# Expert-weight staging in SBUF: nine single-slot pools in a chosen rotation, with the first fetches interleaved and the sync engine's DMAs kept in program order

A Trainium2 kernel in Tile, reviewed for correctness before it was run.

## The reference

~~~python
import jax, jax.numpy as jnp
from jax import lax
import numpy as np
D_MODEL = 1024
BATCH = 1
SEQ = 256
DEPTH = 1
A_HEADS = 8
A_HEAD_DIM = 64
IDX_HEADS = 8
IDX_DIM = 64
TOPK_MAX = 256
B_HEADS = 8
Q_LORA = 384
KV_LORA = 256
QK_NOPE = 64
QK_ROPE = 32
V_DIM = 64
ROPE_THETA = 10000.0
Q_BLOCK = 128
N_EXPERTS = 32
TOP_K = 4
D_FF = 1024
SWIGLU_LIMIT = 7.0
SWIGLU_ALPHA = 1.702
DN_ALPHA = (2 * DEPTH) ** 0.25
DN_BETA = (8 * DEPTH) ** -0.25
LN_EPS = 1e-5
RMS_EPS = 1e-6
A_WIDTH = A_HEADS * A_HEAD_DIM
B_WIDTH = B_HEADS * V_DIM
SPLITS = (A_WIDTH, A_WIDTH, A_WIDTH, IDX_HEADS * IDX_DIM, IDX_DIM, IDX_HEADS,
          Q_LORA, KV_LORA, QK_ROPE, 2 * D_MODEL)
D_IN = sum(SPLITS)
kernel_name = "hybrid_dsa_mla_gated_moe_deepnorm"
def layer_norm(x, g, b):
    xf = x.astype(jnp.float32)
    mu = jnp.mean(xf, axis=-1, keepdims=True)
    var = jnp.mean(jnp.square(xf - mu), axis=-1, keepdims=True)
    return ((xf - mu) * lax.rsqrt(var + LN_EPS) * g + b).astype(x.dtype)
def rms_norm(x, g):
    xf = x.astype(jnp.float32)
    return (xf * lax.rsqrt(jnp.mean(jnp.square(xf), -1, keepdims=True) + RMS_EPS) * g).astype(x.dtype)
def rope(x, positions):
    half = x.shape[-1] // 2
    inv_freq = ROPE_THETA ** (-jnp.arange(half, dtype=jnp.float32) / half)
    ang = positions.astype(jnp.float32)[..., None] * inv_freq
    ang = ang.reshape(ang.shape[:2] + (1,) * (x.ndim - 3) + (half,))
    cos, sin = jnp.cos(ang).astype(x.dtype), jnp.sin(ang).astype(x.dtype)
    x1, x2 = x[..., :half], x[..., half:]
    return jnp.concatenate([x1 * cos - x2 * sin, x1 * sin + x2 * cos], axis=-1)
def sweep_query_blocks(block_fn, seq):
    out = lax.map(block_fn, jnp.arange(seq // Q_BLOCK) * Q_BLOCK)
    out = jnp.moveaxis(out, 0, 1)
    return out.reshape((out.shape[0], seq) + out.shape[3:])
def dsa_attention(q, k, v, q_idx, k_idx, w_idx):
    seq = q.shape[1]
    k_sel = min(TOPK_MAX, seq // 4)
    key_pos = jnp.arange(seq)
    scale = A_HEAD_DIM ** -0.5
    idx_scale = IDX_DIM ** -0.5
    w_scale = IDX_HEADS ** -0.5
    def block(start):
        qb = lax.dynamic_slice_in_dim(q, start, Q_BLOCK, axis=1)
        qib = lax.dynamic_slice_in_dim(q_idx, start, Q_BLOCK, axis=1)
        wb = lax.dynamic_slice_in_dim(w_idx, start, Q_BLOCK, axis=1)
        q_pos = start + jnp.arange(Q_BLOCK)
        causal = key_pos[None, :] <= q_pos[:, None]
        rel = jax.nn.relu(jnp.einsum('bthd,bsd->bths', qib, k_idx).astype(jnp.float32) * idx_scale)
        score = jnp.einsum('bths,bth->bts', rel, wb.astype(jnp.float32) * w_scale)
        score = jnp.where(causal[None], score, -jnp.inf)
        _, sel = lax.top_k(score, k_sel)
        valid = sel <= q_pos[None, :, None]
        k_g = jax.vmap(lambda kb, ib: kb[ib])(k, sel)
        v_g = jax.vmap(lambda vb, ib: vb[ib])(v, sel)
        logits = jnp.einsum('bthd,btkhd->bhtk', qb, k_g).astype(jnp.float32) * scale
        logits = jnp.where(valid[:, None], logits, -jnp.inf)
        p = jax.nn.softmax(logits, axis=-1).astype(v.dtype)
        return jnp.einsum('bhtk,btkhd->bthd', p, v_g)
    return sweep_query_blocks(block, seq)
def mla_attention(q_nope, q_rope, k_nope, k_rope, v):
    seq = q_nope.shape[1]
    key_pos = jnp.arange(seq)
    scale = (QK_NOPE + QK_ROPE) ** -0.5
    def block(start):
        qn = lax.dynamic_slice_in_dim(q_nope, start, Q_BLOCK, axis=1)
        qr = lax.dynamic_slice_in_dim(q_rope, start, Q_BLOCK, axis=1)
        q_pos = start + jnp.arange(Q_BLOCK)
        causal = key_pos[None, :] <= q_pos[:, None]
        logits = (jnp.einsum('bthd,bshd->bhts', qn, k_nope)
                  + jnp.einsum('bthd,bsd->bhts', qr, k_rope)).astype(jnp.float32) * scale
        logits = jnp.where(causal[None, None], logits, -jnp.inf)
        p = jax.nn.softmax(logits, axis=-1).astype(v.dtype)
        return jnp.einsum('bhts,bshd->bthd', p, v)
    return sweep_query_blocks(block, seq)
def routed_experts(h, w_router, b_router, w_up, b_up, w_down, b_down):
    bsz, seq, d = h.shape
    t = h.reshape(-1, d)
    logits = (t @ w_router + b_router).astype(jnp.float32)
    top_vals, top_idx = lax.top_k(logits, TOP_K)
    gates = jax.nn.softmax(top_vals, axis=-1)
    combine = jnp.sum(jax.nn.one_hot(top_idx, N_EXPERTS, dtype=jnp.float32) * gates[..., None], axis=1)
    def expert(acc, p):
        wu, bu, wd, bd, c = p
        a = t @ wu + bu
        g = jnp.minimum(a[:, :D_FF], SWIGLU_LIMIT)
        lin = jnp.clip(a[:, D_FF:], -SWIGLU_LIMIT, SWIGLU_LIMIT)
        y = ((lin + 1.0) * (g * jax.nn.sigmoid(SWIGLU_ALPHA * g))) @ wd + bd
        return acc + c[:, None].astype(t.dtype) * y, None
    acc, _ = lax.scan(expert, jnp.zeros_like(t), (w_up, b_up, w_down, b_down, combine.T))
    return acc.reshape(bsz, seq, d)
def setup_inputs(seed: int = 0) -> dict:
    key = jax.random.key(seed)
    ks = jax.random.split(key, 24)
    f32 = jnp.float32
    L = DEPTH
    def nrm(k, shape, scale):
        return jax.random.normal(k, shape, f32) * scale
    x = nrm(ks[0], (BATCH, SEQ, D_MODEL), 1.0)
    start = jax.random.randint(ks[1], (BATCH, 1), 0, 4096, dtype=jnp.int32)
    positions = start + jnp.arange(SEQ, dtype=jnp.int32)[None, :]
    return {
        "x": x,
        "positions": positions,
        "w_in": nrm(ks[2], (L, D_MODEL, D_IN), D_MODEL ** -0.5),
        "b_gate": nrm(ks[3], (L, 2 * D_MODEL), 0.1),
        "rms_cq": 1.0 + nrm(ks[4], (L, Q_LORA), 0.01),
        "rms_ckv": 1.0 + nrm(ks[5], (L, KV_LORA), 0.01),
        "w_uq": nrm(ks[6], (L, Q_LORA, B_HEADS * (QK_NOPE + QK_ROPE)), Q_LORA ** -0.5),
        "w_ukv": nrm(ks[7], (L, KV_LORA, B_HEADS * (QK_NOPE + V_DIM)), KV_LORA ** -0.5),
        "w_o_a": nrm(ks[8], (L, A_WIDTH, D_MODEL), A_WIDTH ** -0.5),
        "w_o_b": nrm(ks[9], (L, B_WIDTH, D_MODEL), B_WIDTH ** -0.5),
        "w_out": nrm(ks[10], (L, D_MODEL, D_MODEL), D_MODEL ** -0.5 * DN_BETA),
        "ln1_g": 1.0 + nrm(ks[11], (L, D_MODEL), 0.01),
        "ln1_b": nrm(ks[12], (L, D_MODEL), 0.01),
        "w_router": nrm(ks[13], (L, D_MODEL, N_EXPERTS), D_MODEL ** -0.5),
        "b_router": nrm(ks[14], (L, N_EXPERTS), 0.01),
        "w_up": nrm(ks[15], (L, N_EXPERTS, D_MODEL, 2 * D_FF), D_MODEL ** -0.5),
        "b_up": nrm(ks[16], (L, N_EXPERTS, 2 * D_FF), 0.01),
        "w_down": nrm(ks[17], (L, N_EXPERTS, D_FF, D_MODEL), D_FF ** -0.5 * DN_BETA),
        "b_down": nrm(ks[18], (L, N_EXPERTS, D_MODEL), 0.01),
        "ln2_g": 1.0 + nrm(ks[19], (L, D_MODEL), 0.01),
        "ln2_b": nrm(ks[20], (L, D_MODEL), 0.01),
    }
def reference(x, positions, w_in, b_gate, rms_cq, rms_ckv, w_uq, w_ukv, w_o_a, w_o_b,
              w_out, ln1_g, ln1_b, w_router, b_router, w_up, b_up, w_down, b_down,
              ln2_g, ln2_b):
    bsz, seq, _ = x.shape
    offsets = [int(o) for o in np.cumsum(SPLITS)[:-1]]
    for l in range(DEPTH):
        z = x @ w_in[l]
        qa, ka, va, qi, ki, wi, cq, ckv, kr, gates = jnp.split(z, offsets, axis=-1)
        qa = rope(qa.reshape(bsz, seq, A_HEADS, A_HEAD_DIM), positions)
        ka = rope(ka.reshape(bsz, seq, A_HEADS, A_HEAD_DIM), positions)
        va = va.reshape(bsz, seq, A_HEADS, A_HEAD_DIM)
        qi = rope(qi.reshape(bsz, seq, IDX_HEADS, IDX_DIM), positions)
        ki = rope(ki, positions)
        o_a = dsa_attention(qa, ka, va, qi, ki, wi).reshape(bsz, seq, A_WIDTH)
        qb = (rms_norm(cq, rms_cq[l]) @ w_uq[l]).reshape(bsz, seq, B_HEADS, QK_NOPE + QK_ROPE)
        q_nope, q_rope = qb[..., :QK_NOPE], rope(qb[..., QK_NOPE:], positions)
        kv = (rms_norm(ckv, rms_ckv[l]) @ w_ukv[l]).reshape(bsz, seq, B_HEADS, QK_NOPE + V_DIM)
        k_nope, v_b = kv[..., :QK_NOPE], kv[..., QK_NOPE:]
        k_rope = rope(kr, positions)
        o_b = mla_attention(q_nope, q_rope, k_nope, k_rope, v_b).reshape(bsz, seq, B_WIDTH)
        g = jax.nn.sigmoid(gates + b_gate[l]).reshape(bsz, seq, 2, D_MODEL)
        mix = g[:, :, 0] * (o_a @ w_o_a[l]) + g[:, :, 1] * (o_b @ w_o_b[l])
        h = layer_norm(DN_ALPHA * x + mix @ w_out[l], ln1_g[l], ln1_b[l])
        ffn = routed_experts(h, w_router[l], b_router[l], w_up[l], b_up[l], w_down[l], b_down[l])
        x = layer_norm(DN_ALPHA * h + ffn, ln2_g[l], ln2_b[l])
    return x
_drawn_inputs = setup_inputs
def setup_inputs(seed=0):
    import zlib
    import numpy as np
    out = dict(_drawn_inputs(seed))
    spreads = {}
    factors = {'b_gate': 4.568,
     'rms_cq': 8.0,
     'rms_ckv': 8.0,
     'ln1_b': 2.691,
     'b_router': 3.155,
     'b_up': 8.0,
     'b_down': 8.0,
     'ln2_g': 5.675,
     'ln2_b': 5.898}
    for name, (base, spread) in spreads.items():
        noise = np.random.default_rng([zlib.crc32(name.encode()), seed]).standard_normal(out[name].shape)
        drawn = base * np.exp(spread * noise) if base else spread * noise
        out[name] = __import__('jax').numpy.asarray(drawn.astype(out[name].dtype))
    for name, factor in factors.items():
        out[name] = (out[name] * factor).astype(out[name].dtype)
    return out
~~~

## The kernel before

This version passed the check below.

Parts that the change does not touch are left out, as marked.

~~~python
import math
from contextlib import ExitStack, nullcontext
import concourse.bass as bass
import concourse.tile as tile
from concourse import mybir
from concourse.bass import ds
from concourse.masks import make_identity
from concourse._compat import with_exitstack
F32 = mybir.dt.float32
F32R = mybir.dt.float32r
BF16 = mybir.dt.bfloat16
EN = mybir.EngineType
I32 = mybir.dt.int32
AF = mybir.ActivationFunctionType
OP = mybir.AluOpType
AX = mybir.AxisListType
PSUM = bass.MemoryType.PSUM
P = 128
D = 1024
T = 256
NT = T // P
KD = D // P
AH, AD = 8, 64
NSEL = 64
BH, QL, KVL, NOPE, ROPE, VD = 8, 384, 256, 64, 32, 64
NE, TOPK, FF = 32, 4, 1024
CAP = 64
NR1, NR2, NSP = 7, 5, 3
NL2, NX2 = 5, 3
ALPHA = 2.0 ** 0.25
LN_EPS, RMS_EPS = 1e-5, 1e-6
LIMIT, SW = 7.0, 1.702
OQA, OKA, OVA, OQI, OKI, OWI, OCQ, OCKV, OKR, OG = (
    0, 512, 1024, 1536, 2048, 2112, 2120, 2504, 2760, 2792)
NEG = -3.0e38
BIG = 1.0e30
MAGIC = 12582912.0
C1 = 6.28125
C2 = float.fromhex("0x1.fb5p-10")
C3 = 2.0 * math.pi - C1 - C2
PI_IN = 3.1415925
HALF_PI = math.pi / 2
ORDER = """
k0 tab ki qi00 qi01 kr qi10 lat0 lat1 qi11 lat2 uq00 lat3 ix00 lat4 ix10 norms uq01 ix01 causal kn kb0 vb0
uq10 ix11 kb1 sb01 sb00 vb1 qa10 uq11 sb10 tb00 qa00 qa11 ka00 tb01 ka10 tb10 tk0 mb0 tk1 ka01 qa01 mb1 ka11
sb11 tb11 mb2 va mb3 g20 sa00 g00 sa01 sa10 ta00 ta10 ta01 sa11 ta11 g01 ma0 ma1 g21 g70 g71 g40 ma2 ma3 g41
g50 g51 g10 g60 g11 | g30 g61 g31
"""
POOL = "1 4 5 10 14 15 17 18 19 21 22 29 36 38 40 41 43"
FLIP = 1
@with_exitstack
def decoder_layer(ctx: ExitStack, tc: tile.TileContext, A, dbg=None):
    nc = tc.nc
    te, ve, se, ge, sy = nc.tensor, nc.vector, nc.scalar, nc.gpsimd, nc.sync
    cst = ctx.enter_context(tc.tile_pool(name="cst", bufs=1))
    ring1 = tc.alloc_tile_pool(name="ring1", bufs=NR1)
    ps4 = ctx.enter_context(tc.tile_pool(name="ps4", bufs=2, space=PSUM))
    ps2 = ctx.enter_context(tc.tile_pool(name="ps2", bufs=2, space=PSUM))
    ps1 = ctx.enter_context(tc.tile_pool(name="ps1", bufs=2, space=PSUM))
    def pair():
        return ps4.tile([P, 2, 512], F32, name="pair")
    def bank():
        return ps2.tile([P, 512], F32, name="bank")
    def misc():
        return ps1.tile([P, 512], F32, name="misc")
    turn, seq, once = [0], [ring1], []
    def slot(dtype=F32):
        if once:
            return once.pop()
        turn[0] += 1
        pool = seq[(turn[0] - 1) % len(seq)]
        return pool.tile([P, 2048], dtype, name="w")
    def slot2():
        turn[0] += 1
        return seq[(turn[0] - 1) % len(seq)].tile([P, 4096], F32, name="w2")
    def rings(*pools):
        turn[0] = 0
        seq[:] = [p for p, n in pools for _ in range(n)]
    def dump(name, ap):
        if dbg is not None and name in dbg:
            sy.dma_start(dbg[name], ap)
    pre = tc.alloc_tile_pool(name="pre", bufs=1)
    src = tc.alloc_tile_pool(name="src", bufs=1)
    work = tc.alloc_tile_pool(name="work", bufs=2)
    att = tc.alloc_tile_pool(name="att", bufs=1)
    soon = tc.alloc_tile_pool(name="soon", bufs=1)
    xt = slot().rearrange("p (k t) -> p k t", k=KD)
    w0 = slot()
    sy.dma_start(w0[:, :D], A["w_pre"][0][:, :D])
    for i in range(4):
        sy.dma_start(xt[:, 2 * i:2 * i + 2], A["xT"][:, 2 * i:2 * i + 2])
    sy.dma_start(w0[:, D:], A["w_pre"][0][:, D:])
    tmp1 = att.tile([P, 4, T], F32, name="tmp1", tag="v", bufs=2)
    tmp2 = att.tile([P, 4, T], F32, name="tmp2", tag="v", bufs=2)
    pos_i = tmp1[:, 0].bitcast(I32)
    cc = cst.tile([P, 5], F32, name="cc")
    sy.dma_start(cc, A["consts"])
    sy.dma_start(pos_i, A["positions"].to_broadcast([P, T]))
    vecs = cst.tile([21, P], F32, name="vecs")
    sy.dma_start(vecs[0:16], A["b_gate"].rearrange("(a p) -> a p", p=P))
    sy.dma_start(vecs[16:19], A["rms_cq"].rearrange("(a p) -> a p", p=P))
    sy.dma_start(vecs[19:21], A["rms_ckv"].rearrange("(a p) -> a p", p=P))
    def load(i, k, n=2048):
        if i == 0:
            t = w0
        else:
            t = slot()
            sy.dma_start(t[:, :n], A["w_pre"][i][:, :n])
        return t[:, :n].rearrange("p (k c) -> p k c", k=k)
    xh = src.tile([P, KD, T], F32R, name="xh")
    xl = src.tile([P, KD, T], F32R, name="xl")
    flip, spare, aside = [0], [], [int(i) for i in POOL.split()]
    def part(w, a, k, to=None):
        if spare:
            hi, lo = spare[flip[0] % len(spare) if to is None else to]
        else:
            hi, lo = [att.tile([P, 1024], F32R, name=n, bufs=NSP) for n in ("wh", "wl")]
# ... lines 118 to 122 left out
        return [t.rearrange("p (k c) -> p k c", k=k) for t in (hi, lo)]
    def split(src, hi, lo):
        se.copy(hi, src)
        ve.tensor_sub(lo, src, hi.bitcast(F32))
    def mm3(out, lhs, rhs, start, stop):
        te.matmul(out, lhs[0], rhs[0], start=start, stop=False)
# ... lines 129 to 133 left out
    ident = cst.tile([P, P], F32, name="ident")
    make_identity(nc, ident)
    ones = cst.tile([P, P], F32, name="ones")
    ve.memset(ones, 1.0)
    tri = cst.tile([P, 2, P], BF16, name="tri")
# ... lines 139 to 141 left out
    iota1 = cst.tile([P, P], F32, name="iota1")
    ge.iota(iota1, pattern=[[1, P]], base=1, channel_multiplier=0,
            allow_small_or_imprecise_dtypes=True)
    mhalf = cst.tile([P, 4], F32, name="mhalf")
    ve.memset(mhalf, -0.5)
    warm = cst.tile([P, 1], F32, name="warm")
# ... lines 148 to 155 left out
    vecT = cst.tile([P, 21], F32, name="vecT")
# ... lines 157 to 163 left out
    def rope(ps, n, tab, outs):
        xs = soon.tile([P, 2, T], F32, name="rxs", bufs=1)
        m = soon.tile([P, 2, T], F32, name="rm", bufs=1)
        ve.stream_shuffle(xs[:, :n], ps, swap)
        ve.tensor_mul(m[:, :n], ps, tab[0])
        ge.tensor_mul(xs[:, :n], xs[:, :n], tab[1])
        for i, (o, sl) in enumerate(outs):
            (ge if i % 2 == 0 else ve).tensor_add(o, m[sl], xs[sl])
    def tab_a(n):
        return [tr_[:, i, None, :].to_broadcast([P, n, T]) for i in range(2)]
    np_all = (slice(0, P), slice(0, 2))
    def rot():
        return soon.tile([P, 2, T], F32, name="rot", bufs=5)
# ... lines 177 to 183 left out
    kim = soon.tile([P, 1, T], F32, name="kim")
    kam = soon.tile([P, 4, T], F32, name="kam")
    kbm = soon.tile([P, 8, T], F32, name="kbm")
# ... lines 187 to 189 left out
    tr_ = soon.tile([P, 2, T], F32, name="tr_")
    trb = att.tile([P, 2, 2, T], F32, name="trb", tag="p1")
    kr_in = work.tile([P, 1, T], F32, name="kr_in", tag="sq")
    wi = soon.tile([P, NT, 8], F32, name="wi")
    mbias, cbias = [[soon.tile([P, (b + 1) * P], F32, name=f"{n}{b}") for b in range(NT)] for n in ("mbias", "cbias")]
    cq = att.tile([P, 10, T], F32R, name="cq", tag="p0")
    ch, cl = cq[:, 0:5], cq[:, 5:10]
    rs = soon.tile([P, NT, 2], F32, name="rs")
    qsc = soon.tile([P, NT, 2], F32, name="qsc")
    rsk = soon.tile([P, T], F32, name="rsk")
# ... lines 200 to 211 left out
    def rotary_tables():
# ... lines 213 to 224 left out
        ve.scalar_tensor_tensor(rc, ang, HALF_PI, rn, op0=OP.add, op1=OP.add)
        for i, (src, j) in enumerate(((rc, 0), (ang, 0), (rc, 1), (ang, 1))):
            d = tr_[:, i] if i < 2 else trb[:, i - 2, 0]
            ve.tensor_scalar(d, src[:, j], PI_IN, -PI_IN, op0=OP.min, op1=OP.max)
            se.activation(d, d, AF.Sin)
            if i % 2:
# ... lines 231 to 233 left out
    def rope_key():
        kr = work.tile([P, T], F32, name="kr", tag="sq")
# ... lines 236 to 240 left out
        wiT = work.tile([64, T], F32, name="wiT", tag="sq")
# ... lines 242 to 264 left out
    def index_scores(b, g):
        S = (b + 1) * P
        if g == 0:
            held["sc", b] = soon.tile([P, T], F32, name="sc", bufs=2)
        sc, qi = held["sc", b], held["qi", g]
        bg = scores(b, S, lambda r: qi[rows_of(r), r // 2], lambda r: kim[rows_of(r), 0])
        rel = work.tile([P, 4, T], F32, name="rel", tag="pr", bufs=4)
# ... lines 272 to 280 left out
    def selection(b):
        S = (b + 1) * P
# ... lines 283 to 285 left out
        for _ in range(NSEL // 8):
            m8 = work.tile([P, 8], F32, name="m8")
# ... lines 288 to 297 left out
    def latent(i):
# ... lines 299 to 304 left out
        sq = held["sq", i] = work.tile([P, T], F32, name="sq")
# ... lines 306 to 311 left out
    def latent_norms():
        square(4)
        ssv = held["ss"][:, :4].rearrange("p (b j) -> p b j", b=NT)
        for j, n in enumerate((QL, KVL)):
            ve.tensor_scalar(rs[:, :, j], ssv[:, :, j], 1.0 / n, RMS_EPS, op0=OP.mult, op1=OP.add)
        rsf = rs.rearrange("p b j -> p (b j)")
# ... lines 318 to 320 left out
        dg = held["dg"] = soon.tile([P, NT, P], F32, name="dg")
# ... lines 322 to 350 left out
    def value_b(b):
        if b == 0:
            held["vb"] = att.tile([P, NT, 512], F32, name="vb", tag="v", bufs=2)
# ... lines 354 to 358 left out
    def values_a():
        held["va"] = va = att.tile([P, NT, 512], F32, name="va", tag="v", bufs=2)
# ... lines 361 to 372 left out
    def softmax(name, b, q, k, bias, scale):
        S = (b + 1) * P
        bg = scores(b, S, q, k)
        pr = held[name] = work.tile([P, 4, T], F32, name="pr", bufs=4)
        st = work.tile([P, 4, 4], F32, name="st")
# ... lines 378 to 395 left out
    def turned(br, g, b):
        if g == b == 0:
            held["to", br] = [att.tile([P, 10, T], F32, name="pT0", tag="p0")[:, :8], att.tile([P, 8, P], F32, name="pT1", tag="p1"),
                              pre.tile([P, 4, T], F32R, name=br + "h"), pre.tile([P, 4, T], F32R, name=br + "l")]
# ... lines 400 to 416 left out
    def gates(j, a):
        if a == 0:
            held["g", j] = bank().rearrange("p (a t) -> p a t", a=2), pre.tile([P, 2, T], F32, name="gT", bufs=KD), load(16 + j + j // 2, 2)
# ... lines 420 to 454 left out
    per = ctx.enter_context(tc.tile_pool(name="per", bufs=1, reuse_waits="tile", side="right"))
    moe = ctx.enter_context(tc.tile_pool(name="moe", bufs=1, reuse_waits="tile", side="right"))
    ring2 = tc.alloc_tile_pool(name="ring2", bufs=NR2, reuse_waits="tile", side="right")
    xrows = tc.alloc_tile_pool(name="xrows", bufs=1, reuse_waits="tile", side="right")
    rings((ring1, NR1), (ring2, NR2))
    def pieces(t):
        return t[:, 0], t[:, 1]
    spare.append(pieces(per.tile([P, 2, 1024], F32R, name="sh", tag="h")))
    lnv = per.tile([96, P], F32, name="lnv")
    for n in range(3):
        sy.dma_start(lnv[32 * n:32 * n + 32], A["norms"])
    br = per.tile([NE, 1], F32, name="br")
    sy.dma_start(br, A["b_router"].rearrange("(a b) -> a b", b=1))
    brd = per.tile([NE, NE], F32, name="brd")
    ve.tensor_scalar(brd, ident[:NE, :NE], br, None, op0=OP.mult)
    lnx = per.tile([P, 16], F32, name="lnx")
    sy.dma_start(lnx, A["ln1_up"])
    wr = per.tile([P, KD, NE], F32, name="wr")
    sy.dma_start(wr, A["w_router"].rearrange("(k p) e -> p k e", p=P))
    def bias_parts(name, g, out):
        rows = A["b_" + name].rearrange("e (c n) -> (e c) n", n=512)
        raw = per.tile([96, 512], F32, name="braw")
        for i in range(3):
            sy.dma_start(raw[32 * i:32 * i + 32], rows[32 * g:32 * g + 32])
        if name == "up":
            ge.tensor_scalar(raw, raw, cc[:96, 3:4], None, op0=OP.add)
# ... lines 481 to 489 left out
    bdn = per.tile([96, 2, 512], BF16, name="bdown")
    def next_bup(g):
        bup[g] = per.tile([96, 512], BF16, name="bup", bufs=2)
        bias_parts("up", g, bup[g])
    lnp = per.tile([96, P], BF16, name="lnp")
    pick = per.tile([96, 32], BF16, name="pick")
    for i in range(3):
        ve.tensor_copy(pick[32 * i:32 * i + 32], ident[32 * i:32 * i + 32, 32 * i:32 * i + 32])
    fold = per.tile([P, NE], F32, name="fold")
    for i in range(4):
        ve.tensor_copy(fold[32 * i:32 * i + 32], ident[32 * i:32 * i + 32, 32 * i:32 * i + 32])
    spare.append(pieces(moe.tile([P, 2, 1024], F32R, name="sy", tag="y")))
    spare.append(pieces(per.tile([P, 2, 1024], F32R, name="sacc", tag="acc")))
    def router_tables():
        pt = misc()
        te.transpose(pt[:, :32], lnv[:32], ident[:32, :32])
        lnT = per.tile([P, 32], F32, name="lnT")
# ... lines 507 to 509 left out
        wg = per.tile([P, KD, NE], F32, name="wg")
        ge.tensor_mul(wg, wr, lnT[:, 0:8, None].to_broadcast([P, KD, NE]))
        ge.tensor_mul(wr, wr, lnT[:, 8:16, None].to_broadcast([P, KD, NE]))
        part_sums = per.tile([P, 2, NE], F32, name="part_sums")
        for i, t in enumerate((wg, wr)):
            ve.reduce_sum(out=part_sums[:, i], in_=t.rearrange("p k e -> p e k"), axis=AX.X)
        pt = misc()
# ... lines 517 to 519 left out
        rt = per.tile([P, 2, NE], F32, name="rt")
# ... lines 521 to 531 left out
    for name in later:
        steps[name]()
    src.release()
    wg, rt, lnT = router_tables()
    aside.clear()
    flip[0] = FLIP
    mixed_h, mixed_l = [None] * 2, [None] * 2
    for j in range(KD):
# ... lines 540 to 542 left out
        w = part(wo, j % 2, KD)
        for a, o in enumerate((oa, ob)):
            for k in range(4):
                mm3(ps[:, a], (w[0][:, 4 * a + k], w[1][:, 4 * a + k]), (o[0][:, k], o[1][:, k]),
# ... lines 547 to 556 left out
        if j == 3:
            xr = xrows.tile([P, NT, D], F32, name="xr")
            for b in range(NT):
                sy.dma_start(xr[:, b, :], A["x"][b * P:(b + 1) * P, :])
        m = [moe.tile([P, T], F32R, name="m" + n, tag="pm" if n == "h" else "pgT", bufs=2) for n in "hl"]
        split(t[:, 0], *m)
# ... lines 563 to 569 left out
    def bn(src, b, c):
        if c == 0:
            stats[b] = moe.tile([P, 2, 6], F32, name="bs", bufs=2)
        ve.bn_stats(out=stats[b][:, c], in_=src)
    def moments(b):
        mv = moe.tile([P, 2], F32, name="mv", bufs=2)
        ve.bn_aggr(out=mv, in_=stats[b])
        rstd = moe.tile([P, 1], F32, name="rstd", bufs=2)
        ve.tensor_scalar(rstd, mv[:, 1:2], LN_EPS, None, op0=OP.add)
        rsqrt(rstd, rstd)
        return mv[:, 0:1], rstd
    def center(dst, src, c, mean, gb):
        ve.scalar_tensor_tensor(dst, src, mean, gb(0, c), op0=OP.subtract, op1=OP.mult)
    def scale(dst, c, rstd, gb):
        ve.scalar_tensor_tensor(dst, dst, rstd, gb(1, c), op0=OP.mult, op1=OP.add)
    def shift_of(mean, rstd):
        shift = moe.tile([P, 1], F32, name="shift", bufs=2)
# ... lines 587 to 593 left out
    h = per.tile([P, NT, D], F32, name="h")
    lgb = [misc() for _ in range(NT)]
    lgp = [t[:, T:T + NE] for t in lgb]
    uT = moe.tile([P, KD, T], F32, name="uT", tag="y")
    lg = per.tile([P, NT, NE + 4], F32, name="lg")
    ve.memset(lg[:, :, NE:], 3.0e38)
    msk = per.tile([P, NT, NE], BF16, name="msk")
    gate = per.tile([P, NT, NE], F32, name="gate")
# ... lines 602 to 612 left out
    def sum_logits(b):
        s4 = moe.tile([P, P], F32, name="s4", tag="pgT", bufs=2)
        se.copy(s4, lgb[b][:, :P])
        te.matmul(lgp[b], s4, fold, start=True, stop=True)
    def choose(b, mean, rstd):
        ve.scalar_tensor_tensor(lg[:, b, :NE], rt[:, 0], mean, lgp[b], op0=OP.mult, op1=OP.add)
        ve.scalar_tensor_tensor(lg[:, b, :NE], lg[:, b, :NE], rstd, rt[:, 1], op0=OP.mult, op1=OP.add)
        m8 = per.tile([P, 8], F32, name="m8", bufs=2)
        ve.max(out=m8, in_=lg[:, b])
        rep = moe.tile([P, NE + 4], F32, name="rep", bufs=2)
# ... lines 623 to 625 left out
    def gates_of(b, m8):
        sm = moe.tile([P, 4], F32, name="sm", bufs=2)
# ... lines 628 to 633 left out
    def select(e0):
        pm = moe.tile([P, NT, 2, CAP], F32, name="pm", bufs=2)
# ... lines 636 to 638 left out
        return pm
    def shift_scale(dst, src, k, act):
        if act:
            se.activation(dst, src, AF.Identity, bias=lnx[:, 8 + k:9 + k], scale=lnx[:, k:k + 1])
        else:
            ve.tensor_scalar(dst, src, lnx[:, k:k + 1], lnx[:, 8 + k:9 + k], op0=OP.mult, op1=OP.add)
    def columns(b, k):
        return h[:, b].rearrange("p (k q i) -> p k i q", k=4, i=2)[:, k // 2, k % 2]
# ... lines 647 to 654 left out
    def gathered(pt, kk, act):
        xg = moe.tile([P, 4, P], F32, name="xg", bufs=2)
# ... lines 657 to 659 left out
    def put_bias(out, rows, n, stride):
        for i in range(2):
            m = n + stride * i
            te.matmul(out[64 * i:64 * i + 64], pick[:, m:m + 1].to_broadcast([96, CAP]), rows, start=True, stop=False)
    def bias_up(ea, up):
        for c in range(4):
            put_bias(up[c % 2][:, c // 2], bup[ea // 8], 4 * (ea % 8) + c, 4)
            yield
    slot1 = per.tile([P, NT, NE], F32, name="slot1")
    nblk_i = per.tile([P, NE + 1], I32, name="nblk_i")
    def count_blocks():
        pc = bank()[:, :NE]
        te.matmul(pc, tri[:, 1], msk[:, 0], start=True, stop=False)
        te.matmul(pc, tri[:, 1], msk[:, 1], start=False, stop=True)
        cnt = per.tile([P, NE], F32, name="cnt")
        ve.tensor_copy(cnt, pc)
        nblk = per.tile([P, NE + 1], F32, name="nblk")
        ve.tensor_scalar(nblk[:, :NE], cnt, 0.5, None, op0=OP.is_gt)
        for i in range(1, T // CAP):
            ve.scalar_tensor_tensor(nblk[:, :NE], cnt, CAP * i + 0.5, nblk[:, :NE], op0=OP.is_gt, op1=OP.add)
        ve.reduce_max(out=nblk[:, NE:NE + 1], in_=nblk[:, :NE], axis=AX.X)
        ve.tensor_copy(nblk_i, nblk)
    with tc.manual_schedule(engines={EN.PE, EN.DVE, EN.Activation}):
        hb = lambda b, c: h[:, b, half(c)]
        w_out(KD - 1, 0, w)
        for c in range(2):
            residual(uo[0][:, c], 0, c)
        w_out(KD - 1, 1, w)
        for c in range(2):
            transpose_u(0, c)
        for c in range(2):
            residual(uo[1][:, c], 1, c)
        for c in range(2):
            bn(hb(0, c), 0, c)
        st = [moments(0)]
        for c in range(2):
            logits(0, c)
        for c in range(2):
            transpose_u(1, c)
        for c in range(2):
            bn(hb(1, c), 1, c)
        st.append(moments(1))
        sum_logits(0)
        for c in range(2):
            logits(1, c)
        shift = [shift_of(*m) for m in st]
        keep = bank()
        def idle_work(n):
            for _ in range(n):
                te.matmul(keep, tri[:96, 1], bup[0], start=True, stop=True)
        def normalise(b, c):
            se.activation(hb(b, c), hb(b, c), AF.Identity, bias=shift[b], scale=st[b][1])
        up0 = [pair(), pair()]
        fill = bias_up(0, up0)
        next(fill)
        next(fill)
        sum_logits(1)
        idle_work(4)
        top = [choose(b, *st[b]) for b in range(NT)]
        normalise(0, 0)
        normalise(1, 0)
        pr = bank()
        te.matmul(pr[:, 0:NE], tri[:, 0], msk[:, 0], start=True, stop=True)
        te.matmul(pr[:, NE:2 * NE], tri[:, 1], msk[:, 0], start=True, stop=False)
        for _ in fill:
            pass
        idle_work(2)
        te.matmul(pr[:, NE:2 * NE], tri[:, 0], msk[:, 1], start=False, stop=True)
        idle_work(4)
        ve.scalar_tensor_tensor(slot1, pr[:, :2 * NE].rearrange("p (b e) -> p b e", b=NT), 1.0, msk,
                                op0=OP.add, op1=OP.mult)
        pm0 = select(0)
        xg0 = moe.tile([P, 4, P], F32, name="xg", bufs=2)
        firsts = [gather(pm0, 0, (2 * i, 2 * i + 2)) for i in range(2)]
        for k4 in range(4):
            shift_scale(xg0[:, k4], firsts[k4 // 2][:, k4], k4, k4 % 2 == 0)
        for b in range(NT):
            normalise(b, 1)
        for b in range(NT):
            gates_of(b, top[b])
    dump("gate", gate)
    dump("slot1", slot1)
    acc = per.tile([P, NT, D], F32, name="acc")
    ring1.release()
    xrows.release()
    ring2.release()
    ring3 = ctx.enter_context(tc.tile_pool(name="ring3", bufs=NL2, reuse_waits="tile"))
    one1 = ctx.enter_context(tc.tile_pool(name="one1", bufs=1, reuse_waits="tile"))
    ringx = ctx.enter_context(tc.tile_pool(name="ringx", bufs=NX2, reuse_waits="tile", side="right"))
    one2 = ctx.enter_context(tc.tile_pool(name="one2", bufs=1, reuse_waits="tile", side="right"))
    ring4 = ctx.enter_context(tc.tile_pool(name="ring4", bufs=1, reuse_waits="tile", side="right"))
    rings((ring4, 1), (ring3, 3), (ringx, NX2), (ring3, NL2 - 3))
    def add_rows(b, c, ps):
        ve.tensor_add(acc[:, b, half(c)], acc[:, b, half(c)], ps)
    def sigmoid(up, c, y):
        se.activation(y[:, 1, half(c)], up[c][:, 0], AF.Sigmoid, scale=SW)
    def swiglu(up, c, y):
        li, sg = y[:, 0, half(c)], y[:, 1, half(c)]
        ve.tensor_scalar(li, up[c][:, 1], LIMIT + 1.0, 1.0 - LIMIT, op0=OP.min, op1=OP.max)
        ve.scalar_tensor_tensor(sg, up[c][:, 0], LIMIT, sg, op0=OP.min, op1=OP.mult)
        ve.scalar_tensor_tensor(li, sg, LIMIT / (1.0 + math.exp(-SW * LIMIT)), li, op0=OP.min, op1=OP.mult)
    def transpose_y(y, q, room):
        aT = y[:, 1].rearrange("p (j s) -> p j s", j=8)
        yv = y[:, 0].rearrange("s (a p i) -> s a i p", a=2, i=4)
        pt = room.rearrange("p (j s) -> p j s", j=4)
        for j in range(4):
            te.transpose(pt[:, j], yv[:, q, j, :], ident)
        se.copy(aT[:, 4 * q:4 * q + 4], pt)
        return aT
    def up_view(e):
        return A["w_up"][e].rearrange("(k p i) f -> p k (i f)", p=P, i=2)
    def down_view(e):
        return A["w_down"][e].rearrange("(a p i) f -> p a (i f)", p=P, i=4)
    def spread(v, c, ps, last=True):
        for a in range(4):
            j = 8 * v + 4 * c + a
            te.matmul(ps[:, a * P:(a + 1) * P], pick[:, j:j + 1].to_broadcast([96, P]), lnp,
                      start=(a == 0), stop=(last and a == 3))
        return ps
    def last_norm(at):
        for i in range(4):
            se.copy(at[:, i], spread(2 + i // 2, i % 2, misc()))
        return at
    def scaled_residual():
        for c in range(2):
            g = spread(0, c, misc())
            for b in range(NT):
                ve.scalar_tensor_tensor(acc[:, b, half(c)], h[:, b, half(c)], ALPHA, g, op0=OP.mult, op1=OP.mult)
    def halves_of(t):
        return t[:, :2048], t[:, 2048:]
    def fetch_up(e, k, t):
        sy.dma_start(t, up_view(e)[:, k, :])
        return halves_of(t)
    def fetch_down(e, a, t):
        sy.dma_start(t, down_view(e)[:, a, :])
        return halves_of(t)
    ahead = [(fetch_up, i, k) for k in range(KD // 2) for i in range(2)][:-2]
    ahead += [(fetch_down, i, a) for a in range(2) for i in range(2)][:NL2 + NX2 + 1 - len(ahead)]
    early = {(f, e, k): f(e, k, slot2()) for f, e, k in ahead}
    late = [[one2.tile([P, 2048], F32, name="w"), acc.rearrange("p b d -> p (b d)")],
            [one1.tile([P, 2048], F32, name="w"), moe.tile([P, 2048], F32, name="wy", tag="y")]]
    for i in range(2):
        for t, src in zip(late[i], halves_of(up_view(i)[:, KD // 2 - 1])):
            sy.dma_start(t, src)
        early[fetch_up, i, KD // 2 - 1] = late[i]
    def fetch(f, e, k):
        return early.pop((f, e, k)) if (f, e, k) in early else f(e, k, slot2())
    def parts(y, dn, gs, c):
        se.activation(y[:, 0, half(c)], dn[c], AF.Copy, scale=gs)
        ve.scalar_tensor_tensor(y[:, 1, half(c)], dn[c], gs, y[:, 0, half(c)].bitcast(F32),
                                op0=OP.mult, op1=OP.subtract)
    def parts_of(dn, gs):
        y = moe.tile([P, 2, FF], F32R, name="yp", tag="y")
        for c in range(2):
            parts(y, dn, gs, c)
        return y
    def scatter(out, b, c, pT, y, start, stop=True):
        for a in range(2):
            te.matmul(out, pT[:, b, :], y[:, a, half(c)], start=(start and a == 0), stop=(stop and a == 1))
    def slots_of(ea, pm):
        pT = moe.tile([P, NT, P], F32R, name="pgT", bufs=2)
        gs = moe.tile([P, 1], F32, name="gsl", bufs=2)
        pt = bank()
        for b in range(NT):
            te.transpose(pt[:, P * b:P * b + P], pm[:, b].rearrange("p e s -> p (e s)"), ident)
        for b in range(NT):
            te.matmul(pt[:, 2 * P:2 * P + 2], pm[:, b].rearrange("p e s -> p (e s)"), gate[:, b, ea:ea + 2],
                      start=(b == 0), stop=(b == NT - 1))
        se.copy(pT, pt[:, :2 * P].rearrange("p (b t) -> p b t", b=NT))
        for i in range(2):
            ve.tensor_copy(gs[64 * i:64 * i + 64], pt[64 * i:64 * i + 64, 2 * P + i:2 * P + i + 1])
        return pT, gs
    def add_scattered(ea, b, pT, y):
        for c in range(2):
            pa = misc()
            if ea == 0:
                spread(1, c, pa, last=False)
            scatter(pa, b, c, pT, y, ea > 0)
            add_rows(b, c, pa)
    order = tc.manual_schedule(engines={EN.PE, EN.DVE, EN.Activation})
    with order:
        pm, up, xg = pm0, up0, [xg0, None]
        before = None
        def up_products(up, ws, k):
            for c in range(4):
                for i in range(2):
                    te.matmul(up[c % 2][64 * i:64 * i + 64, c // 2], xg[k // 4][:, k % 4, 64 * i:64 * i + 64],
                              ws[i][:, 512 * c:512 * c + 512], start=False, stop=(k == KD - 1))
        def down_products(dn, aT, ws, a, cs=(0, 1), js=(0, 1)):
            for c in cs:
                for j in js:
                    for i in range(2):
                        te.matmul(dn[c][64 * i:64 * i + 64, :], aT[:, 2 * a + j, 64 * i:64 * i + 64],
                                  ws[i][:, D * j + 512 * c:D * j + 512 * c + 512], start=False, stop=(a == 3 and j == 1))
        def bias_down(ea, dn, c):
            put_bias(dn[c], bdn[:, ea // 16], 2 * (ea % 16) + c, 2)
        for ea in range(0, NE - 4, 2):
            for k in range(KD):
                if ea == 0 and k == 2:
                    xg[1] = gathered(gather(pm, 1), 1, lambda k4: k4 % 2 == 0)
                if k % 2 == 0:
                    ws = [fetch(fetch_up, ea + i, k // 2) for i in range(2)]
                up_products(up, [w[k % 2] for w in ws], k)
                if ea == 0 and k == 4:
                    count_blocks()
                if k in (1, 2) and before:
                    add_scattered(ea - 2, k - 1, *before)
                if k == 3:
                    next_pm = select(ea + 2)
                if k == 4:
                    pT, gs = slots_of(ea, pm)
            if ea % 8 == 2 and ea < NE - 8:
                next_bup(ea // 8 + 1)
            y = moe.tile([P, 2, FF], F32, name="y")
            for c in range(2):
                sigmoid(up, c, y)
            swiglu(up, 0, y)
            next_a = gather(next_pm, 0)
            dn = [bank(), bank()]
            aT = transpose_y(y, 0, misc())
            xg = [gathered(next_a, 0, lambda k4: True), None]
            swiglu(up, 1, y)
            for c in range(2):
                bias_down(ea, dn, c)
            for a in range(4):
                if a % 2 == 0:
                    ws = [fetch(fetch_down, ea + i, a // 2) for i in range(2)]
                down_products(dn, aT, [w[a % 2] for w in ws], a)
                if a == 0:
                    transpose_y(y, 1, misc())
                    xg[1] = gathered(gather(next_pm, 1), 1, lambda k4: False)
# ... lines 891 to 898 left out
        gb2 = one1.tile([P, 2048], F32, name="w").rearrange("p (v n) -> p v n", v=4)
        yb = one2.tile([P, 2048], F32, name="w").rearrange("p (a n) -> p a n", a=2)
        wup = {(e, k): fetch_up(e, k, slot2()) for p in (ea, eb) for k in range(KD // 2) for e in (p, p + 1)}
        wdn = {(e, a): fetch_down(e, a, slot2()) for p, a in ((ea, 0), (ea, 1), (eb, 0)) for e in (p, p + 1)}
        for e in (eb, eb + 1):
            wdn[e, 1] = halves_of(slot2())
            sy.dma_start(wdn[e, 1][0], halves_of(down_view(e)[:, 1])[0])
        for c, js in ((0, slice(0, 2)), (1, slice(0, 1)), (1, slice(1, 2))):
            for e in (eb, eb + 1):
                to, of = [t.rearrange("p (j f) -> p j f", j=2)[:, js, half(c)] for t in
                          (wdn[e, 1][1], halves_of(down_view(e)[:, 1])[1])]
                sy.dma_start(to, of)
        ups = lambda p, k: [wup[p + i, k // 2][k % 2] for i in range(2)]
        downs = lambda p, a: [wdn[p + i, a // 2][a % 2] for i in range(2)]
# ... lines 913 to 922 left out
        y = moe.tile([P, 2, FF], F32, name="y")
# ... lines 924 to 935 left out
        def bring(c):
            for b in range(NT):
                te.matmul(halves[c][b], ident, acc[:, b, half(c)], start=True, stop=False)
        for k in range(KD):
            up_products(up, ups(eb, k), k)
# ... lines 941 to 965 left out
        for a in range(3):
            down_products(dn, aTb, downs(eb, a), a)
            if a == 0:
                halves.append([bank() for _ in range(NT)])
                bring(1)
                for c in range(2):
# ... lines 972 to 974 left out
        yp = moe.tile([P, 2, FF], F32R, name="yp", tag="y")
# ... lines 976 to 983 left out
        for b in range(NT):
            scatter(halves[1][b], b, 1, pT, yp, False)
    def final(src, at):
        gb = lambda i, c: at[:, 2 * i + c]
        rows = slot2()[:, :2048].rearrange("p (b d) -> p b d", b=NT)
        dst = lambda b, c: rows[:, b, half(c)]
        bn(src(0, 1), 0, 1)
        st = [moments(0)]
        bn(src(1, 1), 1, 1)
        shift = shift_of(*st[0])
        se.activation(dst(0, 1), src(0, 1), AF.Identity, bias=shift, scale=st[0][1])
        scale_shift_aside(dst(0, 1), 1, gb)
        st.append(moments(1))
        center(dst(0, 0), src(0, 0), 0, st[0][0], gb)
        scale(dst(0, 0), 0, st[0][1], gb)
        for c in range(2):
            center(dst(1, c), src(1, c), c, st[1][0], gb)
            scale(dst(1, c), c, st[1][1], gb)
        for b, c in ((0, 0), (1, 0), (0, 1), (1, 1)):
            sy.dma_start(A["out"][b * P:(b + 1) * P, half(c)], dst(b, c))
    with tc.manual_schedule(engines={EN.PE, EN.DVE, EN.Activation}):
        final(lambda b, c: halves[c][b], gb2)
        for b in range(NT):
            for c in range(2):
                se.copy(acc[:, b, half(c)], halves[c][b])
    def more(e, base):
        sl = moe.tile([P, NT], F32, name="sl")
        gt = moe.tile([P, NT], F32, name="gt")
        ve.tensor_copy(sl, slot1[:, :, ds(e, 1)].rearrange("p b o -> p (b o)"))
        ve.tensor_copy(gt, gate[:, :, ds(e, 1)].rearrange("p b o -> p (b o)"))
        bu = slot2()[0:1, :2048]
        sy.dma_start(bu, A["b_up"][ds(e, 1), :])
        bd = slot2()[0:1, :D]
        sy.dma_start(bd, A["b_down"][ds(e, 1), :])
        ve.tensor_scalar(sl, sl, float(base), None, op0=OP.subtract)
        ve.tensor_scalar(bu[:, D:], bu[:, D:], 1.0, None, op0=OP.add)
        pm, pg = [moe.tile([P, NT, P], F32, name=n, tag="pm", bufs=2) for n in ("pm", "pg")]
# ... lines 1021 to 1024 left out
        for kk in range(KD // 4):
            xg = moe.tile([P, 4, P], F32, name="xg", bufs=2)
            xgs.append(xg)
            pt = misc().rearrange("p (k s) -> p k s", k=4)
            for k4 in range(4):
# ... lines 1030 to 1037 left out
        pgT = moe.tile([P, NT, P], F32, name="pgT", bufs=2)
# ... lines 1039 to 1042 left out
        for k in range(KD):
            if k % 2 == 0:
                t2 = slot2()
                sy.dma_start(t2, w_up_rows[ds(e * (KD // 2) + k // 2, 1)].rearrange("a p f -> p (a f)"))
            t = halves_of(t2)[k % 2]
            for c in range(4):
                te.matmul(up[c % 2][:, c // 2], xgs[k // 4][:, k % 4], t[:, 512 * c:512 * c + 512], start=False, stop=(k == KD - 1))
        y = moe.tile([P, 2, FF], F32, name="y")
# ... lines 1051 to 1058 left out
        for a in range(4):
            if a % 2 == 0:
                t2 = slot2()
                sy.dma_start(t2, w_dn_rows[ds(e * 2 + a // 2, 1)].rearrange("a p f -> p (a f)"))
            t = halves_of(t2)[a % 2]
            for j in range(2):
                for c in range(2):
# ... lines 1066 to 1084 left out
    with tc.If(most > 1):
        at = slot2()[:, :2048].rearrange("p (v n) -> p v n", v=4)
        for b in range(NT):
            bn(acc[:, b, half(0)], b, 0)
        final(lambda b, c: acc[:, b, half(c)], last_norm(at))
_INS = ["x", "positions", "b_gate", "rms_cq", "rms_ckv", "ln1_g", "ln1_b", "w_router", "b_router",
        "w_up", "b_up", "w_down", "b_down", "ln2_g", "ln2_b"]
def _pack(inputs):
# ... lines 1093 to 1122 left out
    blocks += [flat(*(ub[:, :, 4 * g + 2 * i:4 * g + 2 * i + 2] for i in range(2))) for g in range(2)]
    blocks.append(flat(ukv[:, :, [c for h in range(8) for c in r(128 * h, 64)]
                           + [c for h in range(8) for c in r(128 * h + 64, 64)]]))
    for g in range(2):
        blocks += [pair(OQA, g), pair(OKA, g)]
    blocks += [flat(wi[:, 4 * i:4 * i + 4, OVA:OVA + 512]) for i in range(2)]
    for m in range(4):
        blocks.append(flat(*(w[:, :, P * j:P * j + P] for j in (2 * m, 2 * m + 1) for w in (oa, ob))))
        blocks += [flat(*(wi[:, :, OG + D * a + P * j:OG + D * a + P * j + P] for a in range(2)))
                   for j in (2 * m, 2 * m + 1)]
# ... lines 1133 to 1155 left out
def kernel(**inputs):
# ... lines 1157 to 1160 left out
    A = {n: nc.dram_tensor(n, a.shape, mybir.dt.from_np(a.dtype), kind="ExternalInput").ap()
         for n, a in arrays.items()}
    A["out"] = nc.dram_tensor("out", (T, D), F32, kind="ExternalOutput").ap()
# ... lines 1164 to 1168 left out
~~~

## The change

The rings that hold the 16 KiB expert-weight tiles become nine one-slot pools, so that the code chooses which address each fetch of the rotation lands in. The first fetches can then go to the memory that earlier phases free soonest. The four half tiles that hold the last up-projection rows of the first two experts are interleaved among these fetches instead of following them. A manual schedule on the sync engine keeps the DMAs in the order written.

~~~diff
--- before.py
+++ after.py
@@ -25,9 +25,8 @@
 BH, QL, KVL, NOPE, ROPE, VD = 8, 384, 256, 64, 32, 64
 NE, TOPK, FF = 32, 4, 1024
 CAP = 64
 NR1, NR2, NSP = 7, 5, 3
-NL2, NX2 = 5, 3
 ALPHA = 2.0 ** 0.25
 LN_EPS, RMS_EPS = 1e-5, 1e-6
 LIMIT, SW = 7.0, 1.702
 OQA, OKA, OVA, OQI, OKI, OWI, OCQ, OCKV, OKR, OG = (
@@ -742,14 +741,17 @@
     acc = per.tile([P, NT, D], F32, name="acc")
     ring1.release()
     xrows.release()
     ring2.release()
-    ring3 = ctx.enter_context(tc.tile_pool(name="ring3", bufs=NL2, reuse_waits="tile"))
-    one1 = ctx.enter_context(tc.tile_pool(name="one1", bufs=1, reuse_waits="tile"))
-    ringx = ctx.enter_context(tc.tile_pool(name="ringx", bufs=NX2, reuse_waits="tile", side="right"))
-    one2 = ctx.enter_context(tc.tile_pool(name="one2", bufs=1, reuse_waits="tile", side="right"))
-    ring4 = ctx.enter_context(tc.tile_pool(name="ring4", bufs=1, reuse_waits="tile", side="right"))
-    rings((ring4, 1), (ring3, 3), (ringx, NX2), (ring3, NL2 - 3))
+    def home(name, side):
+        return ctx.enter_context(tc.tile_pool(name=name, bufs=1, reuse_waits="tile", side=side))
+    left = [home(f"left{i}", "left") for i in range(5)]
+    one1 = home("one1", "left")
+    right = [home(f"right{i}", "right") for i in range(3)]
+    one2 = home("one2", "right")
+    right.append(home("right3", "right"))
+    homes = [right[3], right[1], left[1], left[2], left[0], left[3], left[4], right[2], right[0]]
+    rings(*((p, 1) for p in homes))
     def add_rows(b, c, ps):
         ve.tensor_add(acc[:, b, half(c)], acc[:, b, half(c)], ps)
     def sigmoid(up, c, y):
         se.activation(y[:, 1, half(c)], up[c][:, 0], AF.Sigmoid, scale=SW)
@@ -792,17 +794,22 @@
         return halves_of(t)
     def fetch_down(e, a, t):
         sy.dma_start(t, down_view(e)[:, a, :])
         return halves_of(t)
-    ahead = [(fetch_up, i, k) for k in range(KD // 2) for i in range(2)][:-2]
-    ahead += [(fetch_down, i, a) for a in range(2) for i in range(2)][:NL2 + NX2 + 1 - len(ahead)]
-    early = {(f, e, k): f(e, k, slot2()) for f, e, k in ahead}
-    late = [[one2.tile([P, 2048], F32, name="w"), acc.rearrange("p b d -> p (b d)")],
-            [one1.tile([P, 2048], F32, name="w"), moe.tile([P, 2048], F32, name="wy", tag="y")]]
-    for i in range(2):
-        for t, src in zip(late[i], halves_of(up_view(i)[:, KD // 2 - 1])):
-            sy.dma_start(t, src)
-        early[fetch_up, i, KD // 2 - 1] = late[i]
+    early = {}
+    parts_at = [[one2.tile([P, 2048], F32, name="w"), acc.rearrange("p b d -> p (b d)")],
+                [one1.tile([P, 2048], F32, name="w"), moe.tile([P, 2048], F32, name="wy", tag="y")]]
+    def fetch_half(e, i):
+        sy.dma_start(parts_at[e][i], halves_of(up_view(e)[:, KD // 2 - 1])[i])
+    in_order = ctx.enter_context(tc.manual_schedule(engines={EN.SP}))
+    for n, (f, e, k) in enumerate([(fetch_up, i, k) for k in range(KD // 2 - 1) for i in range(2)]
+                                  + [(fetch_down, 0, 0), (fetch_down, 1, 0), (fetch_down, 0, 1)]):
+        early[f, e, k] = f(e, k, slot2())
+        for at, h_e, h_i in ((1, 0, 0), (5, 0, 1), (6, 1, 0), (7, 1, 1)):
+            if n == at:
+                fetch_half(h_e, h_i)
+    for e in range(2):
+        early[fetch_up, e, KD // 2 - 1] = parts_at[e]
     def fetch(f, e, k):
         return early.pop((f, e, k)) if (f, e, k) in early else f(e, k, slot2())
     def parts(y, dn, gs, c):
         se.activation(y[:, 0, half(c)], dn[c], AF.Copy, scale=gs)
~~~

## The check

The check is the build for the chip, then a run in the instruction-level simulator with its race detector on. The run must end, and the outputs must be finite and agree with the reference within bounds. The ways it can end:

A. it passes
B. a data race: two accesses to the same memory (SBUF, PSUM or DRAM) that nothing orders, a PSUM bank conflict among them
C. a semaphore race: a wait that different increments can meet, or an increment or clear that is not ordered with a wait and can change what the wait sees
D. deadlock or hang: instructions wait on each other for ever, whether the build finds the cycle, the simulator stops, or the run times out
E. NaN or inf turns up in an output or on the way
F. wrong values: finite, but they differ from the reference by more than the check allows
G. a read of memory that was never written or still holds another tile's data, or an access out of bounds
H. the build refuses the kernel: no space, an operand or instruction that the hardware rules do not allow, or a check of the builder such as low-precision accumulation
I. the chip stops the program with an error

## The review, before the run

**Space and placement.** The old pools were `ring3` (5 × 16 KiB) and `one1` (8) on the left, and `ringx` (3 × 16), `one2` (8) and `ring4` (16) on the right. The new code allocates `left0..4` then `one1`, and `right0..2`, `one2`, `right3`. That is 88 KiB and 72 KiB per partition in the same stack order, so the fit is unchanged. `home` keeps `reuse_waits="tile"`, so each tile still waits for the earlier tenants of its bytes.

**Rotation.** `homes` names all nine pools exactly once: right 3, 1, 2, 0 and left 1, 2, 0, 3, 4. `rings(*((p, 1) for p in homes))` resets `turn` and gives a `seq` of length 9. Tile n therefore reuses the slot of tile n-9. The old rotation also had period 9, with 1, 5 and 3 slots. `ring4` already used a one-slot pool in this rotation, through the main loop and the runtime blocks.

**First fetches.** The enumeration gives six up tiles (k = 0..2, both experts) and three down tiles: (0,0), (1,0), (0,1). The old slice `[:NL2 + NX2 + 1 - len(ahead)]` was `[:3]` and gave the same three. Nine tiles fill nine slots with no reuse. `n` runs 0..8, so the triggers 1, 5, 6 and 7 all fire and each of the four halves is loaded once. `parts_at[e]` holds halves 0 and 1, and `w[k % 2]` reads them at k = 6 and 7 as before.

**Aliased homes of the halves.** `acc` follows `sacc` under tag "acc", and `wy` follows `uT` under tag "y". The former tenants' visible uses precede these DMAs in the code. Later writes to `acc` and the first `y` remain tracked against the matmul reads. `gb2` and `yb` still follow the halves in `one1` and `one2`.

**Sync-engine order against slots.** In the main loop a fetch waits for readers that stand earlier in the code, so program order cannot form a cycle there. The `braw` DMAs of `next_bup` also wait only on earlier readers.

The last two pairs need more care, because their fetches are written before their readers. The order is `wup` of `ea` (0–7), `wup` of `eb` (8–15), `wdn` of `ea` (16–19), then `wdn` of `eb` (20–23). If PE consumes in that order, tile 9 needs only tile 0 released and tile 16 needs only tile 7. Lines 913–965 are partly hidden. Running the downs of `ea` before the ups of `eb` would need tiles 16–19 while 8–15 are held, which is twelve tiles. Nine slots would already have deadlocked in the passing version. The visible up products of `eb` fit the safe order.

`rows` in `final` is the 25th tile of this phase and reuses the slot of tile 15, which is read by then.

**Runtime blocks.** `more` takes eight rotation slots (`bu`, `bd`, four up, two down), so no slot repeats inside one body. `at` and `rows` in the last `If` follow on.

**Names.** `late`, `NL2`, `NX2`, `ring3`, `ringx` and `ring4` have no remaining visible use. The loop now binds `f`, `e`, `k`, `n` and `at` at function scope. No visible nested function captures them as free variables, and `more` takes `e` as a parameter.

**Races, numerics, PSUM.** No compute instruction, bank or dtype changes. DMA dependencies are still generated from tile accesses, and an extra issue order removes no wait.

**Least trusted place.** `in_order = ctx.enter_context(tc.manual_schedule(engines={EN.SP}))` stays open until the function returns. Later manual schedules on PE, DVE and Activation nest inside it, and so do the runtime conditionals. Earlier uses were neither nested nor wrapped around control flow. A builder restriction there would refuse the kernel, and an order applied across engines rather than per engine could deadlock in the last pairs. The engine sets are disjoint and each engine has its own instruction stream, so per-engine order is the natural reading. Under it every wait above resolves.

A 0.80, B 0.02, C 0.01, D 0.06, E 0.005, F 0.01, G 0.01, H 0.08, I 0.005

Forecast: A

## The result

The version passed the check. It also gave the right result on a Trainium2 chip.

## Which parts matter

Each of these was run through the same check:

- the change without its part at lines 29 to 29 (from `NL2, NX2 = 5, 3`) of the kernel before: passed the check

## Why

**Nine early tiles, nine slots.** The list in the new `for n, (f, e, k) in enumerate(...)` loop holds six up tiles and three down tiles. `homes` names each of the nine one-slot pools once, so none of these tiles waits for another to give up its slot; on the ordered sync engine each still issues behind the ones before it.

A repeated name could have hung the kernel. Suppose tile 0 (expert 0, rows k = 0) and tile 1 (expert 1, k = 0) shared a pool. Tile 1's DMA would wait for the last reader of tile 0, a matmul at k = 1. `up_products` alternates `ws[i]` inside each `c`, so PE needs tile 1 already at k = 0. The holder would stand behind the waiter's own data. Not run.

**Later fetches.** Tile n takes the slot of tile n-9. At `ea == 0` the down of expert 1, part 1, is not in `early`, so it becomes tile 9. It waits for tile 0, last read at k = 1, far earlier in the code. Each later fetch in the main loop likewise waits only for readers written before it, so fixed order on the sync engine closes no cycle.

**The last two pairs.** All up tiles are requested before any down tile, in the order `ea` ups (0 to 7 of this group), `eb` ups (8 to 15), `ea` downs (16 to 19), `eb` downs (20 to 23). This is safe if PE consumes them in that order. The visible `up_products(up, ups(eb, k), k)` and `down_products(dn, aTb, downs(eb, a), a)` agree, but part of the stretch is left out. Consuming the `ea` downs first would make tile 17 wait for tile 8, an `eb` up not yet read. The passing run excludes a cycle there.

**The four halves.** The triggers are 1, 5, 6 and 7, and `n` runs from 0 to 8, so `fetch_half` runs once for each half. `w[k % 2]` reads half 0 at k = 6 and half 1 at k = 7, as before. A trigger of 9 would never fire, and `parts_at[1][1]` would then be read at k = 7 without having been loaded. Not run.

Two halves alias `acc` and tag "y". Their former tenants' visible uses stand earlier in the code, and Tile derives the waits from the accesses. `manual_schedule(engines={EN.SP})` adds an order of issue and removes no wait.

**Space.** The left stack is 5 × 16 + 8 = 88 KiB per partition, and the right is 3 × 16 + 8 + 16 = 72 KiB. Both equal the old sums.

**Names.** The new loop rebinds `f`, `e`, `k`, `n` and `at` in the function body. It uses `h_e` and `h_i`, so the tile `h`, which `scaled_residual` and `columns` capture, is untouched. A loop variable called `h` would have replaced it.

**The open schedule.** `in_order` is entered on `ctx` after every visible pool that is entered there, so it closes before them. Its engine set is disjoint from those of the visible schedules nested in it. The pass shows that the builder accepts it around `tc.If`.

**What the runs settle.** The whole change passed and was right on the chip. The one partial run kept `NL2, NX2 = 5, 3`, which no visible new line uses, so it says only that the deletion is immaterial. No run separates the rotation, the interleaving and the sync-engine order, and none shows whether the change is faster.

## On a chip

The Trainium skill's page "DMA: Bandwidth & Descriptors" says that DMAs on one queue are not ordered in completion, so fixed issue order on the sync engine does not by itself guarantee that one DMA's data has landed before a later DMA or a reader touches it, and the semaphore waits must carry every dependency on what an earlier DMA of that queue wrote. A simulator pass does not show real DMA timing. Here the chip run gave the right result, which is evidence for the timing of that run.

## The review in hindsight

The forecast was right. The deciding step was the count: "Nine tiles fill nine slots with no reuse", followed by the rule that tile n reuses the slot of tile n-9 and the check of tiles 9 and 16 in the last pairs against an assumed order of consumption on PE, since that stretch is partly hidden. Checking that triggers 1, 5, 6 and 7 all lie within 0 to 8 closed the unwritten-read suspicion.

The place trusted least, the manual schedule that stays open around nested schedules and conditionals, could not be closed from the visible code; the review named the risk and kept 0.08 on H and 0.06 on D. The run settled it.

One point was passed over. The old `ring3` let a tile take any free slot of five, while the new pools pin it to exactly one. The review equated the two by their period of 9. With consumption in tile order the difference is harmless, but it deserved a sentence.

## What to carry to other kernels

When a multi-slot pool is split into one-slot pools, list the fetches in order, map each to its slot, and check that the previous tenant's last reader stands before the new tile's first reader in engine order. When a DMA queue is also fixed to program order, repeat the check with every earlier DMA on that queue as a further predecessor. Count conditional triggers inside a loop against the loop's range, so that each buffer is loaded exactly once. Issue order on a queue is not completion order, so the semaphore waits must still carry each dependency on what an earlier DMA of that queue wrote.
